# A change to a kernel

A Trainium2 kernel in raw Bass. Each change is traced through the code before it is run; then its result is given, and at the end why.

## The inputs

From the reference program:

~~~python
D_MODEL = 1024
BATCH = 1
SEQ = 512
DEPTH = 2
GRID_W = 64
CTX_LEN = 256
N_MOD = 9
D_FF = 2816
MACARON = 0.5
A_HEADS = 8
QK_NOPE = 64
QK_ROPE = 32
V_DIM = 64
Q_RANK = 384
KV_RANK = 256
A_WIDTH = A_HEADS * V_DIM
ATTN_SCALE = 1.0 / math.sqrt(QK_NOPE + QK_ROPE)
ROPE_BASE = 10000.0
Q_BLOCK = 128
CHUNK = 128
B_GROUPS = 4
B_GROUP_CH = 128
B_WIDTH = B_GROUPS * B_GROUP_CH
OFF_KV = Q_RANK
OFF_KR = Q_RANK + KV_RANK
OFF_B = OFF_KR + QK_ROPE
IN_E = OFF_B + 2 * B_WIDTH
CONV_W = 31
LN_EPS = 1e-5
RMS_EPS = 1e-6
ALPHA = (2 * DEPTH) ** 0.25
BETA = (8 * DEPTH) ** -0.25
N_EVEN = (DEPTH + 1) // 2
N_ODD = DEPTH // 2
_first_inputs = first_inputs
_narrow_inputs = first_inputs
DEPTH_2 = 1
GLA_HEADS = 4
GLA_DK = 128
GLA_DV = 128
GLA_RANK = 16
GLA_TAU = 16.0
GLA_CHUNK = 16
DIL_PATTERNS = ((128, 1), (512, 4), (2048, 16))
DIL_GROUPS = 3
DIL_HEADS = 4
DIL_DH = 128
DIL_BLOCK = 128
N_GROUPS = 4
EXPERTS_PER_GROUP = 8
N_EXPERTS = N_GROUPS * EXPERTS_PER_GROUP
TOP_K = 2
def setup_inputs(seed=0):
    out = dict(first_inputs(seed))
    for name, value in second_inputs(seed + 1).items():
        if name != "x":
            out[name + "_2"] = value
    return out
def setup_inputs(seed=0):
    import zlib
    import numpy as np
    out = dict(_drawn_inputs(seed))
    spreads = {}
    factors = {'gla_out_norm_g_2': 3.579,
     'dil_q_norm_g_2': 8.0,
     'dil_k_norm_g_2': 8.0,
     'b_branch_gate_2': 8.0,
     'b_router_group_2': 6.793,
     'b_router_expert_2': 6.36,
     'norm2_g_2': 2.827}
    for name, (base, spread) in spreads.items():
        noise = np.random.default_rng([zlib.crc32(name.encode()), seed]).standard_normal(out[name].shape)
        drawn = base * np.exp(spread * noise) if base else spread * noise
        out[name] = jnp.asarray(drawn.astype(out[name].dtype))
    for name, factor in factors.items():
        out[name] = (out[name] * factor).astype(out[name].dtype)
    return out
~~~

## The kernel

This version passes the check below. Parts that the changes do not touch are left out, as marked.

~~~python
import math
from contextlib import ExitStack
import concourse.bass as bass
from concourse import mybir
P = 128
ACT = mybir.ActivationFunctionType
ALU = mybir.AluOpType
AXX = mybir.AxisListType.X
F32 = mybir.dt.float32
F32R = mybir.dt.float32r
U32 = mybir.dt.uint32
I32 = mybir.dt.int32
D = 1024
KD = D // P
S = 512
# ... lines 16 to 31 left out
TAPS = 31
# ... lines 33 to 35 left out
NCH = S // GC
GLA_TAU = 16.0
GROUPS = 3
EXPERTS = 32
EG = 8
NG = 4
# ... lines 42 to 47 stand in the diff
           ("dil_k_norm_g_2", 3), ("b_branch_gate_2", 16), ("norm2_g_2", 8)]
COLUMN = {}
_at = 0
for _name, _rows in VECTORS:
    COLUMN[_name] = _at
# ... lines 53 to 56 left out
    def sem(self, name):
        s = self.nc.alloc_semaphore(name)
        self.stage_sems.append(s)
        return s
# ... lines 61 to 64 left out
class Extra:
    def __init__(self, layer, first, count, conds, early=False):
        self.layer, self.first, self.count, self.conds, self.early = layer, first, count, conds, early
# ... lines 68 to 86 left out
class WeightRing:
    def __init__(self, ring, landed):
        self.ring, self.landed = ring, landed
        self.sections, self.total, self.issued, self.taken, self.entered = [], 0, 0, 0, 0
        self.used = {}
# ... lines 92 to 95 left out
        base, per, _, _, source = self.sections[n]
# ... lines 97 to 108 left out
    def issue(self, sp, upto):
        upto = min(upto, self.total)
        for n, (base, per, bodies, tail, _) in enumerate(self.sections):
# ... lines 112 to 133 left out
        base, per, bodies, tail, _ = self.sections[self.entered - 1]
# ... lines 135 to 157 left out
def sweep(w, cols=256):
    def source(view, i, r):
        n = w.shape[1]
        if isinstance(i, int):
            at = (SLOTS * i + r) * cols
            width = min(cols, n - at)
# ... lines 164 to 176 left out
        kk = 2 * (r - KD)
# ... lines 178 to 214 left out
        at = (1 - r % 2) * D + (r // 2) * 256 + i * 512
# ... lines 216 to 247 left out
def load_and_modulate(k, chosen, gate_rows):
    nc, a, W = k.nc, k.a, k.weights
    NT = T0 // P
    with ExitStack() as st:
        sb = lambda n, shape, dt=F32: st.enter_context(nc.sbuf_tensor(n, shape, dt))
        rows, vec = sb("token_rows", [P, NT, D]), sb("vector_rows", [P, COL_TILES, P])
        w_hi, w_lo = sb("ada_w_hi", [P, 2, SLOT], F32R), sb("ada_w_lo", [P, 2, SLOT], F32R)
        cond4 = sb("ada_cond", [P, KD, P], F32R)
        mrows = sb("ada_rows", [P, 2 * D])
        sem = lambda n: k.sem(f"ld_{n}")
        s_x = [sem(f"tokens{i}") for i in range(NT // 2)]
# ... lines 259 to 267 stand in the diff
        cols = half(6)[:, 0:144].rearrange("p (m w) -> p m w", w=2)
        turned = lambda j: half((4, 5, 7)[j % 3])
        FIRST = ("c", "c_ctx")
        COLUMNS = {KD + 1: (0, 6), KD + 2: (6, 11), KD + 3: (11, 16)}
        def x_part(j):
            t, h = divmod(j, 2)
            return k.X[:, 4 * h:4 * h + 4, t * P:(t + 1) * P], turned(j).rearrange("p (a b) -> p a b", a=4)
        @block.sync
        def _(sp):
            for name in FIRST:
                sp.dma_start(vec[COLUMN[name]:COLUMN[name] + KD, 0, :], k.flat[name]).then_inc(s_first, 16)
            sp.dma_start(k.ident[:], a["k_ident"]).then_inc(s_con, 16)
# ... lines 280 to 283 left out
        def _(pool):
# ... lines 285 to 289 left out
            for name, count in VECTORS:
                if name in FIRST:
                    continue
                done = 0
                while done < count:
                    row = COLUMN[name] + done
                    m = min(P - row % P, count - done)
                    pool.dma_start(vec[row % P:row % P + m, row // P, :], k.flat[name][done:done + m, :]).then_inc(s_vec, 16)
# ... lines 298 to 303 stand in the diff
                return pe.transpose(half(6)[:, at:at + P], vec[:, c, :], k.ident[:])
            def turn_tokens(j):
# ... lines 306 to 308 left out
                if j >= 3:
                    pe.wait_ge((s_xa, s_xd)[(j - 3) % 2], (j - 3) // 2 + 1)
                for c in range(4):
                    ins = pe.transpose(turned(j)[:, c * P:(c + 1) * P], rows[:, t, (4 * h + c) * P:(4 * h + c + 1) * P], k.ident[:])
                ins.then_inc(s_xt, 1)
            def product(n):
                for piece in range(2):
# ... lines 316 to 321 left out
                    ins.then_inc(s_done, 1)
            pe.wait_ge(s_con, 16)
            pe.wait_ge(s_first, 32)
            pe.transpose(half(6)[:, 512 - 2 * KD:512], vec[0:2 * KD, 0, :], k.ident[0:2 * KD, 0:2 * KD]).then_inc(s_vt, 1)
# ... lines 326 to 328 left out
            for n in range(FIRST_MOD):
# ... lines 330 to 341 left out
                if n == KD - 1:
                    pe.wait_ge(s_xa, NT)
                    pe.wait_ge(s_xd, NT)
                if n == KD + 1:
                    pe.wait_ge(s_row, 4)
                    pe.wait_ge(s_vc, 2)
                if n in COLUMNS:
                    for m in range(*COLUMNS[n]):
# ... lines 350 to 355 stand in the diff
                raw = W.take(act)
                for at in (0, 1024):
                    if n >= 2:
                        act.wait_ge(s_done, 2 * n - 3 + at // 1024)
                    act.activation(w_hi[:, n % 2, at:at + 1024], raw[:, at:at + 1024], ACT.Copy).then_inc(s_hi, 1)
# ... lines 361 to 363 left out
            act.wait_ge(s_pad, 1)
            act.activation(cond4[:, :, 0:2], k.cond[:].rearrange("p w k -> p k w"), ACT.Copy).then_inc(s_chi, 1)
            for j in range(0, 2 * NT, 2):
                act.wait_ge(s_xt, j + 1)
                act.activation(*x_part(j), ACT.Copy).then_inc(s_xa, 1)
            for n in range(FIRST_MOD):
                chunk_hi(n)
                if n == KD:
                    act.wait_ge(s_done, 2 * KD)
                    for r in (0, 2):
                        act.activation(mrows[:, 512 * r:512 * r + 512], half(r), ACT.Copy).then_inc(s_row, 1)
            act.wait_ge(s_done, 2 * FIRST_MOD)
            act.activation(gate_rows[:, 0:512], half(4), ACT.Copy).then_inc(s_gate, 1)
            act.wait_ge(s_gate, 1)
        @block.vector
        def _(dve):
            n = [0]
            link = lambda ins: chained(dve, s_ch, n, ins)
            def chunk_lo(c):
                for at in (0, 1024):
                    dve.wait_ge(s_hi, 2 * c + 1 + at // 1024)
# ... lines 385 to 422 left out
        for at, width in halves:
# ... lines 424 to 426 left out
def ffn_stage(k, name, l, s, idx, segments, extra=None, norm=None, gate=None):
    nc, W = k.nc, k.weights
    T = sum(n for _, _, n in segments)
# ... lines 430 to 433 left out
    with ExitStack() as st:
        sb = lambda n, shape, dt: st.enter_context(nc.sbuf_tensor(f"{name}_{n}", shape, dt))
        h_hi, h_lo = sb("h_hi", [P, KD, T], F32R), sb("h_lo", [P, KD, T], F32R)
        f_hi, f_lo = sb("hidden_hi", [P, FG, T], F32R), sb("hidden_lo", [P, FG, T], F32R)
        w_hi, w_lo = sb("weights_hi", [P, 2, SLOT], F32R), sb("weights_lo", [P, 2, SLOT], F32R)
        tmp = sb("swiglu", [P, 2, T], F32)
        sem = lambda n: k.sem(f"{name}_{n}")
        s_hi, s_lo, s_mod, s_xhi, s_xlo, s_tile, s_silu, s_mul, s_fhi, s_flo, s_scaled, s_add = (
# ... lines 442 to 444 left out
        s_acc, s_col, s_ch, s_sum = sem("modulation_sums"), sem("modulation_columns"), sem("chain"), sem("x_sum")
        s_gcol, s_gate = sem("gate_columns"), sem("gate_ready")
        A, conds = (extra.count, extra.conds) if extra else (0, 0)
        if extra:
            slots = 4 // conds
            acc = sb("modulation_acc", [P, slots, conds, 256], F32)
        cols = k.PS[3][:, T0:T0 + 144].rearrange("p (m w) -> p m w", w=2)
        block = st.enter_context(nc.Block())
        G, U, Y = k.PS[0:2], k.PS[2:4], k.PS[0:2]
# ... lines 454 to 471 left out
        def _(pe):
            def group(i, n):
                for c in range(n + 4):
# ... lines 475 to 490 left out
                    def step(b, kk):
# ... lines 492 to 518 left out
            def columns(i, n, steps):
# ... lines 520 to 661 left out
class Ledger:
    def __init__(self, k):
        self.sem = {n: [k.sem(f"norm_{n}{u}") for u in range(2)] for n in STEPS}
        self.chain, self.cols, self.rescaled, self.kept = (k.sem(f"norm_{n}") for n in ("chain", "columns", "rescaled", "kept"))
        self.done = {n: 0 for n in STEPS}
        self.norms, self.n_kept, self.n = 0, 0, [0]
class Boundary:
    def __init__(self, k, st, name, ledger, columns, bufs, operand, keeps=True, **changed):
        sb = lambda n: st.enter_context(k.nc.sbuf_tensor(f"{name}_{n}", [P, KD], F32))
        self.k, self.ledger, self.gain, self.shift, self.source = k, ledger, *columns, k.X
        self.h_hi, self.h_lo = operand
        self.R, self.ssq, self.sq, self.z = bufs
        self.A, self.B, self.AG, self.AB = (sb(n) for n in ("scale", "shift", "alpha_gain", "alpha_shift"))
        self.base = dict(ledger.done)
        for n, count in STEPS.items():
            ledger.done[n] += changed.get(n, count)
        ledger.norms += 1
        self.idle = dict(mean=0, var=0, lo=(0, 0))
        self.nth = ledger.norms
        self.kept_before = ledger.n_kept
        ledger.n_kept += KD if keeps else 0
# ... lines 683 to 690 left out
    def bank(self, u, m):
        r = 4 * u + m % 3
        return self.k.PS[r // 2][:, 512 * (r % 2):512 * (r % 2) + HALF]
    def sums(self, u):
# ... lines 695 to 721 left out
        self.inc(act.activation(R, R, ACT.Exp, scale=-0.5), "root", u)
# ... lines 723 to 741 left out
        self.inc(dve.tensor_tensor(self.ssq, self.sq[:, 0, :] if kk == 1 else self.ssq, self.sq[:, kk, :], ALU.add), "acc", u)
# ... lines 743 to 759 left out
        at = self.half(u)
# ... lines 761 to 787 left out
    def __init__(self, k, st, name, ledger, l, idx, ln, bufs, operand, bias=None):
        super().__init__(k, st, name, ledger, [k.col[:, COLUMN[n] + ln:COLUMN[n] + ln + KD] for n in ("ln_g", "ln_b")], bufs, operand)
        self.mod, self.idx, self.bias = k.mod[l], idx, bias
# ... lines 791 to 793 left out
        shift, scale = self.mod[:, 0, j:j + 8], self.mod[:, 0, j + 8:j + 16]
# ... lines 795 to 803 left out
class Activated(Boundary):
    def __init__(self, k, st, name, ledger, columns, bufs, operand):
        super().__init__(k, st, name, ledger, columns, bufs, operand, keeps=False, added=0, tiles=0)
        self.source = self.finished = None
# ... lines 808 to 814 left out
        for kk in range(KD):
# ... lines 816 to 826 left out
    def columns(self, dve):
# ... lines 828 to 840 left out
        at = self.half(u)
        self.inc(dve.tensor_tensor(self.h_lo[:, kk, at], self.z[:, kk % 4, :], self.h_hi[:, kk, at].bitcast(F32), ALU.subtract), "lo", u)
class Twice(Boundary):
    def __init__(self, k, st, name, ledger, columns, second_gain, bufs, operand):
        super().__init__(k, st, name, ledger, columns, bufs, operand, squared=2 * KD, var=2, rs=2, root=4, scaled=2 * KD)
        self.second_gain = second_gain
    def columns(self, dve):
# ... lines 848 to 864 left out
        for kk in range(KD):
# ... lines 866 to 882 left out
        at = self.half(u)
# ... lines 884 to 887 left out
        for kk in range(KD):
            dve.tensor_scalar(self.k.X[:, kk, 0:S], self.k.X[:, kk, 0:S], self.shift[:, kk:kk + 1], None, ALU.add).then_inc(self.ledger.kept, 1)
        self.wait_kept(dve)
HALF = S // 2
# ... lines 892 to 915 left out
class Ffn(Opening):
    def __init__(self, k, st, name, l, s, idx, extra, bufs, base):
        self.k, self.idx, self.extra, self.base, self.mod = k, idx, extra, base, k.mod[l]
        self.h_hi, self.h_lo, self.f_hi, self.f_lo, self.w_hi, self.w_lo, self.tmp, self.acc = bufs
        self.per = len(group_loads(FG, extra))
        self.A = extra.count if extra else 0
        assert self.per % SLOTS == 0
        sem = lambda n: k.sem(f"{name}_{n}")
        (self.s_hi, self.s_lo, self.s_mod, self.s_xhi, self.s_xlo, self.s_tile, self.s_silu, self.s_mul, self.s_fhi, self.s_flo, self.s_scaled,
         self.s_add) = (sem("weights_hi"), sem("weights_lo"), sem("modulated"), sem("h_hi"), sem("h_lo"), sem("tiles"), sem("silu"),
                        sem("product"), sem("hidden_hi"), sem("hidden_lo"), sem("scaled"), sem("added"))
        self.s_nrm, self.s_xn, self.s_acc, self.s_col, self.s_ch, self.s_sum = (
            sem("x_scaled"), sem("x_normed"), sem("modulation_sums"), sem("modulation_columns"), sem("chain"), sem("x_sum"))
        self.n = [0]
        self.cols = k.PS[3][:, T0:T0 + 144].rearrange("p (m w) -> p m w", w=2)
        self.loads = 2 + FGS * self.per + len(group_loads(FREST, extra))
# ... lines 932 to 953 left out
        before = sum(extras_of(n, self.extra)[:steps[0]])
# ... lines 955 to 970 left out
    def pe_chunk(self, pe, i, n, c, x_ready=None):
        k = self.k
        G, U, Y = k.PS[0:2], k.PS[2:4], k.PS[0:2]
# ... lines 974 to 977 left out
        bank = (Y if c >= n else U if c % 2 else G)
# ... lines 979 to 989 left out
        def step(b, kk):
# ... lines 991 to 1040 left out
    def act_gate(self, act, i, c, halves=False):
        k = self.k
        for b in range(2):
            f = 2 * (c // 2) + b
            tmp = self.tmp[:, b, :]
            if c % 2 == 0:
# ... lines 1047 to 1049 left out
                G = by_bank(k.PS[b]) if halves else k.PS[b][:, 0:S]
# ... lines 1051 to 1083 left out
    def dve_gate(self, dve, i, c, halves=False):
        k = self.k
        for b in range(2):
            f = 2 * (c // 2) + b
            tmp = self.tmp[:, b, :]
# ... lines 1089 to 1104 left out
        before = sum(extras_of(n, self.extra)[:c])
# ... lines 1106 to 1141 left out
        first = self.extra.first
# ... lines 1143 to 1148 left out
class Projection:
    def __init__(self, k, st, name, source, bufs, base):
        self.k, self.source, self.base = k, source, base
        self.x_hi, self.x_lo, self.w_hi, self.w_lo = bufs
        sem = lambda n: k.sem(f"{name}_{n}")
        self.s_xhi, self.s_xlo, self.s_hi, self.s_lo = sem("x_hi"), sem("x_lo"), sem("weights_hi"), sem("weights_lo")
        self.loads = 4
    PIECES = 2
# ... lines 1157 to 1164 left out
    def bank(self, nb, u, x):
        return self.k.PS[0][:, 512 * x + HALF * u:512 * x + HALF * u + HALF] if x < 2 else nb.bank(u, x)
# ... lines 1167 to 1188 left out
        for kk in range(KD):
# ... lines 1190 to 1201 left out
    def pe_rest(self, pe, nb, during):
        for u in range(2):
            for x in range(2, KD):
# ... lines 1205 to 1211 left out
                for kk in range(KD):
                    ins = split_product(pe, nb.bank(u, x), hi[:, kk, b * P:(b + 1) * P], lo[:, kk, b * P:(b + 1) * P],
                                        self.x_hi[:, kk, nb.half(u)], self.x_lo[:, kk, nb.half(u)], [(0, HALF)], kk == 0, kk == KD - 1)
                    if kk == KD - 1:
# ... lines 1216 to 1233 stand in the diff
        raw = self.k.weights.landed_at(act, self.base + c)
        if c >= 2:
            act.wait_ge(self.s_tile, 2 * (c - 2) + 2)
        act.activation(self.region(self.w_hi, c), raw, ACT.Copy).then_inc(self.s_hi, 1)
    def dve_lo(self, dve, i, c, n):
        dve.wait_ge(self.s_hi, c + 1)
        raw = self.k.weights.ring[:, (self.base + c) % SLOTS, :]
        dve.tensor_tensor(self.region(self.w_lo, c), raw, self.region(self.w_hi, c).bitcast(F32), ALU.subtract).then_inc(self.s_lo, 1)
    def pe_chunk(self, pe, c):
        hi, lo = (wide(self.region(w, c)) for w in (self.w_hi, self.w_lo))
        pe.wait_ge(self.s_lo, c + 1)
        for b in range(2):
            m = 2 * (c // 2) + b
            pe.wait_ge(self.s_gate if c % 2 == 0 else self.s_value, m - 1)
# ... lines 1248 to 1251 left out
    def bank(self, m):
        return self.k.PS[m % 4][:, 512:1024]
    def pe_taps(self, pe, m):
        pe.wait_ge(self.s_value, m + 1)
        if m == 0:
# ... lines 1257 to 1273 stand in the diff
            act.wait_ge(self.s_tile, 2 * c + b + 1)
            if m >= 2:
                act.wait_ge(self.s_value, m - 1)
            bank, out = (by_bank(self.k.PS[b]), split_halves(self.tmp[:, b, :])) if c == 0 else (self.k.PS[b][:, 0:S], self.tmp[:, b, :])
            act.activation(out, bank, ACT.Sigmoid, bias=self.bias(KD + m)).then_inc(self.s_gate, 1)
    def dve_values(self, dve, c):
        for b in range(2):
            m = 2 * (c // 2) + b
            dve.wait_ge(self.s_gate, m + 1)
# ... lines 1283 to 1286 left out
            dve.scalar_tensor_tensor(out, bank, self.bias(m), gates, ALU.add, ALU.mult).then_inc(self.s_value, 1)
    def pe_rest(self, pe):
        for q in range(4):
# ... lines 1290 to 1292 left out
            if q == 0:
                continue
            self.pe_taps(pe, 2 * q - 2)
            self.pe_taps(pe, 2 * q - 1)
# ... lines 1297 to 1328 stand in the diff
                else:
                    dve.wait_ge(self.s_acc, last[m])
                    ins = dve.scalar_tensor_tensor(out, x, self.wdw(w * KD + m), out, ALU.mult, ALU.add)
                ins.then_inc(self.s_acc, 1)
                self.n_acc += 1
                last[m] = self.n_acc
            during(step)
# ... lines 1336 to 1347 stand in the diff
                    self.dve_lo(dve, 0, 2 * q + 4, 0)
# ... lines 1349 to 1354 stand in the diff
                self.dve_values(dve, 2 * q + 3)
        self.dve_out(dve, (6,))
        between()
        self.dve_out(dve, (7,))
class Halves:
    ORDER = ((0, 1, 2, 3), (1, 2, 0, 3))
    def __init__(self, k, st, name, bufs, spare, base):
        self.k, self.base, self.spare = k, base, spare
        self.h_hi, self.h_lo, self.w_hi, self.w_lo = bufs
        sem = lambda n: k.sem(f"{name}_{n}")
        self.s_hi, self.s_lo = ([sem(f"{n}{c}") for c in range(4)] for n in ("weights_hi", "weights_lo"))
        self.loads = 4
        self.order = [[2 * c + b for c in self.ORDER[u] for b in range(2)] for u in range(2)]
    def sync(self, sp):
# ... lines 1369 to 1375 stand in the diff
        raw = self.k.weights.landed_at(act, self.base + c)
        act.activation(self.region(0, c), raw, ACT.Copy).then_inc(self.s_hi[c], 1)
    def chunk_lo(self, eng, c):
        eng.wait_ge(self.s_hi[c], 1)
        raw = self.k.weights.ring[:, (self.base + c) % SLOTS, :]
        eng.tensor_tensor(self.region(1, c), raw, self.region(0, c).bitcast(F32), ALU.subtract).then_inc(self.s_lo[c], 1)
    def pe_half(self, pe, before, nb, u, during):
        for j, c in enumerate(self.ORDER[u]):
            pe.wait_ge(self.s_lo[c], 1)
            hi, lo = (wide(self.region(part, c)) for part in range(2))
            def step(b, kk):
# ... lines 1387 to 1407 left out
class Gates(Opening):
    def __init__(self, k, st, name, bufs, base, out):
        self.k, self.base, self.out = k, base, out
        self.h_hi, self.h_lo, self.w_hi, self.w_lo = bufs
        sem = lambda n: k.sem(f"{name}_{n}")
        self.s_hi, self.s_lo, self.s_tile, self.s_out = sem("weights_hi"), sem("weights_lo"), sem("tiles"), sem("gates")
        self.loads = 2
# ... lines 1415 to 1429 left out
    for kk in range(KD):
# ... lines 1431 to 1437 left out
    for kk in range(KD):
# ... lines 1439 to 1442 left out
class Crossing:
    def __init__(self, nb, gate, order, bank, following, first=0, done=None, free=(4, 6), sums=(3, 4, 1), adds=None):
        self.nb, self.gate, self.order, self.bank, self.following, self.first = nb, gate, order, bank, following, first
        self.done, self.free = first if done is None else done, free
        self.mean_at, self.var_tile, self.var_at = sums
        self.adds = adds or dict(mean=[0], centre={4: [1]}, var=[2, 3], sweep={0: [4], 1: [5], 2: [6], 4: [7]})
# ... lines 1449 to 1465 left out
        for kk in range(KD):
# ... lines 1467 to 1472 left out
        for kk in range(KD):
# ... lines 1474 to 1477 left out
        for kk in range(KD):
# ... lines 1479 to 1482 left out
        for kk in range(KD):
            nb.act_square(act, 1, kk)
        nb.act_root(act, 1)
        for kk in range(KD):
# ... lines 1487 to 1536 left out
        for kk in range(KD):
# ... lines 1538 to 1541 left out
        for kk in range(KD):
# ... lines 1543 to 1546 left out
        for kk in range(KD):
# ... lines 1548 to 1550 left out
        for kk in range(KD):
            nb.act_square_again(act, 1, kk)
        nb.act_root(act, 1, 1)
        for kk in range(KD):
# ... lines 1555 to 1558 left out
        for kk in range(KD):
# ... lines 1560 to 1563 left out
        for kk in range(4):
# ... lines 1565 to 1573 left out
        for kk in range(KD):
# ... lines 1575 to 1577 left out
class Activation(Crossing):
    def __init__(self, nb, following, after):
        self.nb, self.following, self.after, self.order = nb, following, after, [list(range(KD))] * 2
# ... lines 1581 to 1597 left out
        for kk in range(KD):
            nb.act_square(act, 0, kk)
        nb.act_root(act, 0)
        for kk in range(KD):
            nb.act_hi(act, 0, kk)
        self.following.act_chunk(act, 2)
        for kk in range(KD):
# ... lines 1605 to 1607 left out
        for kk in range(KD):
            nb.act_hi(act, 1, kk)
    def dve(self, dve):
        nb, after = self.nb, self.after
        nb.dve_last_sum(dve, 0, self.order[0])
        nb.dve_last_sum(dve, 1, self.order[1])
        for kk in range(KD):
# ... lines 1615 to 1621 left out
        centre_and_square(dve, nb, 1, early({3: (0, 1), 7: (2,)}))
        nb.dve_rs(dve, 1)
# ... lines 1624 to 1630 stand in the diff
        sb = lambda n, shape, dt=F32: st.enter_context(nc.sbuf_tensor(f"trunk_{n}", shape, dt))
        source = room[:, 0:KD * S].rearrange("p (k t) -> p k t", k=KD)
        h_hi, h_lo = operand
        w_hi, w_lo = sb("weights_hi", [P, 3 * SLOT], F32R), sb("weights_lo", [P, 3 * SLOT], F32R)
        tmp, acc = sb("swiglu", [P, 2, S]), sb("modulation_acc", [P, 4, 256])
        norm_bufs = sb("rstd", [P, S]), k.x_sum[:, S:S + HALF], k.X[:, :, S:S + HALF], sb("scaled", [P, 4, HALF])
        ledger = Ledger(k)
        at = [W.taken]
# ... lines 1639 to 1651 left out
        n11.idle.update(mean=5, lo=(4, 0))
        n12 = Twice(k, st, "n12", ledger, (of_col("ln_g", 40), of_col("ln_b", 40)), norm_columns(k, "norm1_g_2"), norm_bufs, operand)
        n12.idle["lo"] = (20, 15)
        with ExitStack() as hidden:
# ... lines 1656 to 1669 stand in the diff
        cn.source, cn.finished = conv_out, conv.s_out
        by_m = [list(range(KD))] * 2
        by_tail = [[2 * t + b for t in ORDER[u] for b in range(2)] for u in range(2)]
        gate = lambda l, idx: lambda m: k.mod[l][:, 0, 24 * idx + 16 + m:24 * idx + 17 + m]
        to_one = Crossing(n01, gate(0, 1), by_m, lambda u, x: out.bank(n01, u, x), one, first=2, sums=(4, 4, 6),
                          adds=dict(mean=[], centre={4: [2]}, var=[3], sweep={0: [4], 1: [5], 2: [6], 4: [7]}))
        to_two = Crossing(n02, gate(0, 2), by_tail, n02.bank, two)
        to_conv = Crossing(n10, gate(1, 0), by_tail, n10.bank, conv)
# ... lines 1678 to 1688 left out
        def _(pool):
            to_one.pool(pool)
            to_two.pool(pool)
            for edge in (conv.Y[:, :, 0:PAD], conv.Y[:, :, PAD + S:]):
                pool.memset(edge, 0.0).then_inc(conv.s_edges, 1)
# ... lines 1694 to 1699 stand in the diff
        @block.tensor
        def _(pe):
# ... lines 1702 to 1726 left out
            pe.wait_ge(last.s_out, 1)
            idle_products(k, pe, k.PS[0], 5)
        @block.scalar
        def _(act):
# ... lines 1731 to 1745 left out
                stage.act_group(act, FGS, FREST, tail=True)
                over.act(act)
            through(one, to_two)
            through(two, to_conv)
            conv.act_rest(act, lambda kk: n10.act_keep(act, kk))
            back.act_chunk(act, 0)
            act.wait_ge(conv.s_tile, 14)
            back.act_chunk(act, 1)
            to_back.act(act)
            to_three.act(act)
# ... lines 1756 to 1799 left out
    before = k.X[:, 0, 0:T] if m == 1 else k.x_sum[:, 0:T]
    dve.tensor_tensor(k.x_sum[:, 0:T], before, k.X[:, m, 0:T], ALU.add).then_inc(done, 1)
class Job:
    def __init__(self, pe, act=None, dve=None, chunk=None):
        self.pe, self.act, self.dve, self.chunk = pe, act, dve, chunk
class InputNorm:
    def __init__(self, k, st, segments, z, squares, idx):
        sb = lambda n, shape: st.enter_context(k.nc.sbuf_tensor(f"n00_{n}", shape, F32))
        self.k, self.segments, self.z, self.idx = k, segments, z, idx
        self.sq, self.ssq, self.R = *squares, sb("rstd", [P, T0])
        self.A, self.B = sb("scale", [P, 2, KD]), sb("shift", [P, 2, KD])
        self.AG, self.AB = sb("alpha_gain", [P, KD]), sb("alpha_shift", [P, KD])
        sem = lambda n: k.sem(f"n00_{n}")
        (self.s_mean, self.s_cen, self.s_sq, self.s_var, self.s_rs, self.s_root, self.s_cols, self.s_z, self.s_rescaled, self.s_chain,
         self.s_acc) = (
            sem("mean"), sem("centred"), sem("squared"), sem("var"), sem("rs"), sem("root"), sem("columns"), sem("scaled"), sem("rescaled"),
            sem("chain"), sem("square_sums"))
        self.mu, self.var = k.PS[0][:, 0:T0], k.PS[1][:, 0:T0]
# ... lines 1818 to 1823 left out
        for at, n in halves:
# ... lines 1825 to 1827 left out
        for kk in range(KD):
# ... lines 1829 to 1837 left out
        for kk in range(KD):
# ... lines 1839 to 1849 left out
        for i, (which, at, n, kk) in enumerate(self.steps()):
            act.wait_ge(self.s_z, i + 1)
            act.activation(x_hi[:, kk, at:at + n], self.z[:, kk % 2, at:at + n], ACT.Identity, bias=self.B[:, which, kk:kk + 1]).then_inc(done, 1)
    def dve_columns(self, dve):
        n = [0]
        link = lambda ins: chained(dve, self.s_chain, n, ins)
        gain, shift = (self.k.col[:, COLUMN[x]:COLUMN[x] + KD] for x in ("ln_g", "ln_b"))
        j = 24 * self.idx
        for which, _, _ in self.segments:
            of = lambda at: self.k.mod[0][:, which, at:at + KD]
            dve.tensor_tensor(self.A[:, which, :], gain, of(j + 8), ALU.mult)
            link(dve.tensor_tensor(self.B[:, which, :], shift, of(j + 8), ALU.mult))
            dve.tensor_tensor(self.B[:, which, :], self.B[:, which, :], of(j), ALU.add)
        dve.tensor_scalar(self.AG[:], gain, ALPHA, None, ALU.mult)
        link(dve.tensor_scalar(self.AB[:], shift, ALPHA, None, ALU.mult))
        dve.sem_inc(self.s_cols, 1)
    def dve_centre(self, dve):
        dve.wait_ge(self.s_mean, 1)
        for kk in range(KD):
# ... lines 1869 to 1880 left out
        which, at, n, kk = self.steps()[i]
# ... lines 1882 to 1886 left out
        for i, (which, at, n, kk) in enumerate(self.steps()):
# ... lines 1888 to 1897 left out
        for kk in range(KD):
# ... lines 1899 to 1902 left out
class Parts:
    def __init__(self, k, st, name, *sources, width=S, norm=None, ready=None, loaded=None):
        sb = lambda n, shape: st.enter_context(k.nc.sbuf_tensor(f"{name}_{n}", shape, F32R))
        self.width, self.norm = width, norm
        self.w_hi, self.w_lo = sb("w_hi", [P, 2, SLOT]), sb("w_lo", [P, 2, SLOT])
        self.tiles, self.rhs, self.rows, self.cols = [], [], [], []
        self.loads, self.ready = [], ready or loaded
        if ready:
            self.rhs.append((*ready, 0))
        if loaded:
            parts = [sb(f"h_{n}", [P, KD, width]) for n in ("hi", "lo")]
            self.rhs.append((*parts, 0))
            for kk in range(0, KD, 2):
                self.loads += [(kk // 2, part[:, kk:kk + 2, :], src[:, kk:kk + 2, :]) for part, src in zip(parts, loaded)]
        for n, (x, kt) in enumerate(sources):
            hi, lo = sb(f"x{n}_hi", [P, kt, width]), sb(f"x{n}_lo", [P, kt, width])
            self.rhs.append((hi, lo, len(self.tiles)))
            for kk in range(kt):
                if len(x.shape) == 4:
                    halves = lambda part: part[:, kk, :].rearrange("p (u t) -> p u t", u=2)
                    self.tiles.append((x[:, kk, :, :], halves(hi), halves(lo)))
                else:
                    self.tiles.append((x[:, kk, 0:width], hi[:, kk, :], lo[:, kk, :]))
# ... lines 1926 to 1951 left out
    def narrow_product(self, chunk, col=0, width=S):
# ... lines 1953 to 1962 left out
    def token_jobs(self, dve, act=lambda t: None):
# ... lines 1964 to 1972 left out
        def part(t):
# ... lines 1974 to 1985 left out
    PIECES = 2
# ... lines 1987 to 1992 left out
    def pieces(self, chunk):
        size = self.cols[chunk] * self.rows[chunk]
        n = size // self.PIECES
        return [slice(n * x, n * x + n) for x in range(self.PIECES)] if chunk == 0 else [slice(0, size)]
    def product(self, chunk, m, source=0, first=False, width=S):
        x_hi, x_lo, at = self.rhs[source]
# ... lines 1999 to 2022 left out
        sem = lambda n: k.sem(f"{name}_{n}")
        s = Core()
        s.out, s.act, s.dve, s.chain, s.load, s.pool = (
            sem("products"), sem("act"), sem("dve"), sem("chain"), sem("load"), sem("pool"))
# ... lines 2027 to 2390 left out
def latent_attention(k, QT, KT, V, AB, P_hi, P_lo):
# ... lines 2392 to 2394 left out
    with ExitStack() as st:
# ... lines 2396 to 2404 left out
        T = lambda n: k.PS[2][:, 512 * (n % 2):512 * (n % 2) + 512]
# ... lines 2406 to 2533 left out
def second_block(k, room, out, stop):
    nc = k.nc
    k.h_dram = [nc.dram_tensor(f"normed_input{i}", (P, KD, S), F32R).ap() for i in range(2)]
    with ExitStack() as st:
        R, OG = (room[:, at:at + GH * S].rearrange("p (h t) -> p h t", h=GH) for at in (0, GH * S))
        with ExitStack() as early:
            alibi_room = early.enter_context(nc.sbuf_tensor("alibi_room", [P, 2 * KD * S], F32))
        with ExitStack() as inner:
            operand = [inner.enter_context(nc.sbuf_tensor(f"operand_{n}", [P, KD, S], F32R)) for n in ("hi", "lo")]
# ... lines 2543 to 2569 left out
    def __init__(self, sb):
        N = GH * NCH
        self.one = sb("decay_of_chunk", [P, N])
        self.before = {g: sb(f"decay_before_in_{g}", [P, N]) for g in self.LEVELS}
        self.behind = {g: sb(f"decay_behind_in_{g}", [P, N]) for g in self.LEVELS}
        self.whole = {g: sb(f"decay_of_{g}", [P, N // g]) for g in self.LEVELS}
# ... lines 2576 to 2691 left out
    def __init__(self, k, OG):
        self.k, self.first, self.OG = k, None, OG
        self.s_sum, self.s_ln, self.s_exp, self.s_gated, self.s_done = (k.sem(f"gs_{n}") for n in ("sums", "logs", "roots", "gated", "scaled"))
# ... lines 2695 to 2911 left out
def dilated_scores(k, dil, shared, OA):
# ... lines 2913 to 2918 left out
    with ExitStack() as st:
# ... lines 2920 to 2934 left out
        T = lambda j: k.PS[2][:, 512 * (j % 2):512 * (j % 2) + 512]
# ... lines 2936 to 3113 left out
def project_and_route(k, MX, XR, XG, gates, last_gates, pairs, ids, tokens):
# ... lines 3115 to 3117 left out
    with ExitStack() as st:
# ... lines 3119 to 3154 left out
        PIECES = 2
# ... lines 3156 to 3384 left out
def experts(k, XR, XG, pairs, ids, tokens, gates, last_gates, out):
    nc = k.nc
    raw, landed = k.raw, k.raw_landed
    with ExitStack() as st:
# ... lines 3389 to 3397 left out
        s_hi, s_lo, s_mm, s_xt, s_xh, s_xl, s_silu, s_he, s_ht, s_hh, s_hl, s_ya = (
# ... lines 3399 to 3415 left out
        XP, G, U, Y, HP = k.PS[0], k.PS[1][:, 0:512], k.PS[1][:, 512:1024], k.PS[2], k.PS[3][:, 0:512]
# ... lines 3417 to 3492 left out
        def _(pe):
# ... lines 3494 to 3532 left out
            def step(m, u, more=True):
# ... lines 3534 to 3581 left out
        def _(act):
# ... lines 3583 to 3610 left out
            def step(m, u, more=True):
# ... lines 3612 to 3651 left out
        def _(dve):
# ... lines 3653 to 3672 left out
            def step(m, u, more=True):
# ... lines 3674 to 3725 left out
def build(nc, a, out, stop=None):
# ... lines 3727 to 3729 left out
    k.flat = {
# ... lines 3731 to 3733 left out
        "o_w_dw": flat(a["o_w_dw"], "o w (k p) -> (o w k) p"),
# ... lines 3735 to 3737 left out
        if name not in k.flat:
            k.flat[name] = flat(a[name], "o (k p) -> (o k) p")
# ... lines 3740 to 3745 stand in the diff
        k.b_mod = lambda l: k.col[:, COLUMN["b_mod"] + 72 * l:COLUMN["b_mod"] + 72 * l + 72]
        k.cond = sb("cond", [P, 2, KD])
        k.cond2 = sb("conv_bias", [P, KD])
        k.X = sb("X", [P, KD, T0])
        k.x_sum = sb("x_sum", [P, T0])
        ring = sb("weight_ring", [P, SLOTS, SLOT])
        k.PS = [st.enter_context(nc.psum_tensor(f"banks{i}", [P, 1024], F32)) for i in range(4)]
        landed = [st.enter_context(nc.semaphore(f"weights_landed{i}")) for i in range(SLOTS)]
# ... lines 3754 to 3757 left out
        with ExitStack() as first:
            chosen = first.enter_context(nc.sbuf_tensor("ada_chosen", [P, 2], F32))
            gate_rows = first.enter_context(nc.sbuf_tensor("ada_gate_rows", [P, D], F32))
# ... lines 3761 to 3820 left out
~~~

## The check

Each version is built for the chip and then run in the instruction-level simulator with its race detector on. The run must end, and the outputs must be finite and agree with the reference within bounds. A version can fail by a data race, a semaphore race, a deadlock, NaN or inf, wrong values, a read of memory that it has not written, or a refusal by the build. The simulator fills memory that was never written with NaN and refuses most reads of bytes that still belong to an earlier tile. The race detector takes semaphore waits and drains, with what follows from them, as order. Queue order serves between TensorE's matmuls and transposes, except in the row-tile case below; on another engine it does not order a compute instruction's write after an earlier compute instruction's read, whatever the distance. It also counts as data races, when nothing orders them, two engines on one PSUM bank and 32-partition quadrant, reads included; two matmuls from different row tiles of one tiling mode into one bank and quadrant; and two Pool instructions in which different Q7 cores both read or both write the same 16 partitions, the cores being counted from each operand's start partition. A wait on an engine's compute instruction covers its earlier compute instructions. Most reads of SBUF or PSUM bytes last written under another tensor's name are refused, padding included.

## Change 1, to the kernel above

~~~diff
--- before.py
+++ after.py
@@ -42,6 +42,7 @@
 DE = 512
 SLOTS = 4
 SLOT = 2048
+BLOCK = 32
 VECTORS = [("c", 8), ("c_ctx", 8), ("b_mod", 144), ("ln_g", 48), ("ln_b", 48), ("e_q_norm", 3), ("e_kv_norm", 2),
            ("o_b_pw1", 16), ("o_w_dw", 8 * TAPS), ("o_b_dw", 8), ("o_ln_g", 8), ("o_ln_b", 8), ("o_b_out", 8),
            ("norm1_g_2", 8), ("b_gla_a_2", 4), ("gla_out_norm_g_2", 1), ("dil_q_norm_g_2", 3),
@@ -259,9 +260,9 @@
         s_con, s_first, s_vec, s_zero, s_clear, s_vt, s_vc, s_silu, s_chi, s_clo = (
             sem("consts"), sem("first_vectors"), sem("vectors"), sem("vector_zeros"), sem("cleared"), sem("vectors_turned"),
             sem("vectors_copied"), sem("silu"), sem("cond_hi"), sem("cond_lo"))
-        s_hi, s_lo, s_done, s_xt, s_xa, s_xd, s_row, s_gate, s_cols, s_ch, s_pad = (
+        s_hi, s_lo, s_done, s_xt, s_xa, s_xd, s_row, s_gate, s_cols, s_ch, s_pad, s_fold = (
             sem("w_hi"), sem("w_lo"), sem("products"), sem("x_turned"), sem("x_copied_act"), sem("x_copied_dve"), sem("mod_rows"),
-            sem("gate_rows"), sem("mod_columns"), sem("chain"), sem("cond_padded"))
+            sem("gate_rows"), sem("mod_columns"), sem("chain"), sem("cond_padded"), sem("fold"))
         block = st.enter_context(nc.Block())
         base = W.taken
         half = lambda r: k.PS[r // 2][:, 512 * (r % 2):512 * (r % 2) + 512]
@@ -298,6 +299,9 @@
                     done += m
                     n += 1
             k.n_vec = n
+            pool.wait_ge(s_con, 16)
+            for i in range(0, P, BLOCK):
+                pool.tensor_copy(k.fold[i:i + BLOCK, :], k.ident[i:i + BLOCK, i:i + BLOCK]).then_inc(s_fold, 1)
         @block.tensor
         def _(pe):
             def turn_vectors(c, at):
@@ -350,6 +354,7 @@
                         ins = pe.matmul(cols[:, m, :], mrows[0:34, m * P:(m + 1) * P], chosen[0:34, :], start=True, stop=True)
                     ins.then_inc(s_cols, 1)
             pe.wait_ge(s_clear, 2)
+            pe.wait_ge(s_fold, P // BLOCK)
         @block.scalar
         def _(act):
             def chunk_hi(n):
@@ -1216,18 +1221,19 @@
                         nb.inc(ins, "tiles", u)
                     during(u, x, kk)
 class Convolution(Opening):
-    def __init__(self, k, st, name, bufs, base, Y, out, tmp, diag):
-        self.k, self.base, self.Y, self.out, self.tmp, self.diag = k, base, Y, out, tmp, diag
+    def __init__(self, k, st, name, bufs, base, Y, out, tmp, shifted, taps, columns):
+        self.k, self.base, self.Y, self.out, self.tmp = k, base, Y, out, tmp
+        self.shifted, self.taps, self.columns = shifted, taps, columns
         self.h_hi, self.h_lo, self.w_hi, self.w_lo = bufs
         sem = lambda n: k.sem(f"{name}_{n}")
         self.s_hi, self.s_lo, self.s_tile, self.s_gate, self.s_value, self.s_edges = (
             sem("weights_hi"), sem("weights_lo"), sem("tiles"), sem("gates"), sem("values"), sem("edges"))
-        self.s_diag, self.s_tap, self.s_acc, self.s_out = sem("diagonals"), sem("taps"), sem("sums"), sem("convolved")
+        self.s_spread, self.s_diag, self.s_tap, self.s_acc, self.s_out = (
+            sem("tap_columns"), sem("diagonals"), sem("taps"), sem("sums"), sem("convolved"))
+        self.s_shift = [sem(f"shifted{i}") for i in range(3)]
         self.loads = 8
         self.bias, self.wdw, self.bdw = (norm_columns(k, n) for n in ("o_b_pw1", "o_w_dw", "o_b_dw"))
         self.n_acc = 0
-        self.first_diag = [sum(ON_PE[:m]) for m in range(KD + 1)]
-        self.n_diag = 0
     def sync(self, sp):
         self.k.weights.ahead(sp, lambda i, r: (self.s_lo, 4 * i + r + 1))
     def act_hi(self, act, i, c, n):
@@ -1257,17 +1263,42 @@
             pe.wait_ge(self.s_edges, 2)
         if m >= 4:
             pe.wait_ge(self.s_out, m - 3)
-        for w in range(ON_PE[m]):
-            n = self.first_diag[m] + w
-            pe.wait_ge(self.s_diag, n + 1)
-            pe.matmul(self.bank(m), self.diag[:, n % 8, :], self.Y[:, m, w:w + S], start=w == 0, stop=w == ON_PE[m] - 1).then_inc(self.s_tap, 1)
-    def act_diagonals(self, act, upto):
-        for n in range(self.n_diag, upto):
-            m = max(j for j in range(KD) if self.first_diag[j] <= n)
-            if n >= 8:
-                act.wait_ge(self.s_tap, n - 7)
-            act.activation(self.diag[:, n % 8, :], self.k.ident[:], ACT.Copy, scale=self.wdw((n - self.first_diag[m]) * KD + m)).then_inc(self.s_diag, 1)
-        self.n_diag = upto
+        pe.wait_ge(self.s_diag, m + 1)
+        pe.wait_ge(self.s_shift[m % 3], (m // 3 + 1) * 16 * STACK * STACK)
+        for g in range(GROUPS_ON_PE[m]):
+            for b in range(STACK):
+                ins = pe.matmul(self.bank(m)[b * BLOCK:(b + 1) * BLOCK], self.tap(m, b, g), self.shifted[m % 3][b][:, STACK * g:STACK * g + S],
+                                start=g == 0, stop=g == GROUPS_ON_PE[m] - 1)
+        ins.then_inc(self.s_tap, 1)
+    def tap(self, m, b, g):
+        n = b * MAX_GROUPS + g
+        return self.taps[:, 4 * (m % 2) + n // 8, BLOCK * (n % 8):BLOCK * (n % 8) + BLOCK]
+    def act_shifts(self, act, m):
+        if m == 0:
+            act.wait_ge(self.s_edges, 2)
+        act.wait_ge(self.s_value, m + 1)
+        if m >= 3:
+            act.wait_ge(self.s_tap, m - 2)
+        width = S + STACK * (GROUPS_ON_PE[m] - 1)
+        for b in range(STACK):
+            for j in range(STACK):
+                act.dma_start(self.shifted[m % 3][b][j * BLOCK:(j + 1) * BLOCK, 0:width],
+                              self.Y[b * BLOCK:(b + 1) * BLOCK, m, j:j + width]).then_inc(self.s_shift[m % 3], 16)
+    def dve_columns(self, dve):
+        first = COLUMN["o_w_dw"]
+        of_taps = self.k.col[:, first:first + STACK * MAX_GROUPS * KD].rearrange("p (g j m) -> p j m g", j=STACK, m=KD)
+        for b in range(STACK):
+            for j in range(STACK):
+                dve.tensor_copy(self.columns[j * BLOCK:(j + 1) * BLOCK, :, b, :], of_taps[b * BLOCK:(b + 1) * BLOCK, j, :, :]).then_inc(self.s_spread, 1)
+    def pool_taps(self, pool, m):
+        if m == 0:
+            pool.wait_ge(self.s_spread, STACK * STACK)
+        if m >= 2:
+            pool.wait_ge(self.s_tap, m - 1)
+        for b in range(STACK):
+            for g in range(GROUPS_ON_PE[m]):
+                ins = pool.tensor_scalar(self.tap(m, b, g), self.k.fold[:], self.columns[:, m, b, g:g + 1], 0.0, ALU.mult, ALU.add)
+        ins.then_inc(self.s_diag, 1)
     def act_gates(self, act, c):
         for b in range(2):
             m = 2 * (c // 2) + b
@@ -1297,32 +1328,30 @@
         self.pe_taps(pe, 6)
         self.pe_taps(pe, 7)
     def act_rest(self, act, keep):
-        upto = lambda m: self.first_diag[m]
         self.act_hi(act, 0, 2, 0)
         self.act_gates(act, 0)
         self.act_hi(act, 0, 3, 0)
+        for m in (0, 1):
+            self.act_shifts(act, m)
         for q in range(1, 4):
             if q < 3:
                 self.act_hi(act, 0, 2 * q + 2, 0)
             self.act_gates(act, 2 * q)
-            self.act_diagonals(act, min(upto(2 * q - 2) + 8, upto(2 * q)))
             if q < 3:
                 self.act_hi(act, 0, 2 * q + 3, 0)
-            self.act_diagonals(act, upto(2 * q))
+            for m in (2 * q, 2 * q + 1):
+                self.act_shifts(act, m)
             for kk in (range(4 * q - 4, 4 * q) if q < 3 else ()):
                 keep(kk)
-        self.act_diagonals(act, upto(KD))
     def dve_taps(self, dve, q, during):
         pair = (2 * q, 2 * q + 1)
         if q == 0:
             dve.wait_ge(self.s_edges, 2)
         dve.wait_ge(self.s_value, 2 * q + 2)
         last = {}
-        for step in range(TAPS - min(ON_PE[m] for m in pair)):
+        for step in range(TAPS - STACK * GROUPS_ON_PE[2 * q]):
             for m in pair:
-                w = ON_PE[m] + step
-                if w >= TAPS:
-                    continue
+                w = STACK * GROUPS_ON_PE[m] + step
                 x, out = self.Y[:, m, w:w + S], self.out[:, m, 0:S]
                 if step == 0:
                     ins = dve.tensor_scalar(out, x, self.wdw(w * KD + m), self.bdw(m), ALU.mult, ALU.add)
@@ -1336,12 +1365,13 @@
         dve.wait_ge(self.s_acc, self.n_acc)
     def dve_out(self, dve, tiles):
         for m in tiles:
-            dve.wait_ge(self.s_tap, self.first_diag[m + 1])
+            dve.wait_ge(self.s_tap, m + 1)
             dve.tensor_tensor(self.out[:, m, 0:S], self.bank(m), self.out[:, m, 0:S], ALU.add).then_inc(self.s_out, 1)
     def dve_rest(self, dve, between):
         self.dve_lo(dve, 0, 2, 0)
         self.dve_values(dve, 1)
         self.dve_lo(dve, 0, 3, 0)
+        self.dve_columns(dve)
         for q in range(4):
             def during(step):
                 if step == 4 and q < 2:
@@ -1349,6 +1379,8 @@
                 if step == 8 and q:
                     self.dve_out(dve, (2 * q - 2, 2 * q - 1))
             self.dve_taps(dve, q, during)
+            if q == 3:
+                self.dve_out(dve, (4, 5))
             if q < 2:
                 self.dve_lo(dve, 0, 2 * q + 5, 0)
             if q < 3:
@@ -1369,7 +1401,7 @@
         self.k.weights.ahead(sp, lambda i, r: (self.s_lo[r], 1))
     def region(self, part, c):
         if c == 3:
-            return self.spare[part][:]
+            return self.spare[part]
         at = SLOT * (2, 0, 1)[c]
         return (self.w_hi, self.w_lo)[part][:, at:at + SLOT]
     def act_chunk(self, act, c):
@@ -1624,7 +1656,10 @@
         self.following.chunk_lo(dve, 3)
         after.dve_add(dve, 0, 3)
         scale_and_split(dve, nb, 1, early({1: (4,), 5: (5,)}))
-ON_PE = (10, 10, 11, 11, 11, 11, 12, 12)
+STACK = P // BLOCK
+GROUPS_ON_PE = (4, 4, 4, 4, 4, 4, 7, 7)
+MAX_GROUPS = 7
+SHIFTED = S + STACK * (MAX_GROUPS - 1)
 def trunk(k, room, operand, gates):
     nc, W = k.nc, k.weights
     with ExitStack() as st:
@@ -1656,14 +1691,21 @@
             f_hi, f_lo = (hidden.enter_context(nc.sbuf_tensor(f"trunk_{n}", [P, FG, S], F32R)) for n in ("hidden_hi", "hidden_lo"))
         with ExitStack() as convolved:
             conv_out = convolved.enter_context(nc.sbuf_tensor("trunk_convolved", [P, KD, S], F32))
-            spare = [convolved.enter_context(nc.sbuf_tensor(f"trunk_spare{i}", [P, SLOT], F32R)) for i in range(2)]
+            both = convolved.enter_context(nc.sbuf_tensor("trunk_spare", [P, 2 * SLOT], F32R))
+            spare = [both[:, SLOT * i:SLOT * i + SLOT] for i in range(2)]
+        pieces = lambda x, n, at=0: [x[:, at + SHIFTED * i:at + SHIFTED * i + SHIFTED].bitcast(F32) for i in range(n)]
+        in_spare, in_hi, in_lo = pieces(both, 7), pieces(w_hi, 3, 2 * SLOT), pieces(w_lo, 1, 2 * SLOT)
+        acc_row = acc[:].rearrange("p a b -> p (a b)")
+        n_columns = KD * STACK * MAX_GROUPS
+        shifted = [in_spare[0:4], in_spare[4:7] + in_lo, in_hi + [acc_row[:, n_columns:n_columns + SHIFTED]]]
+        columns = acc_row[:, 0:n_columns].rearrange("p (m b g) -> p m b g", m=KD, b=STACK)
         bufs = (h_hi, h_lo, f_hi, f_lo, w_hi, w_lo, tmp, acc)
         in_bufs = (h_hi, h_lo, w_hi, w_lo)
         out = base(Projection(k, st, "e_out", source, in_bufs, at[-1]))
         one = base(Ffn(k, st, "f01", 0, 1, 2, MOD_IN_F01, bufs, at[-1]))
         two = base(Ffn(k, st, "f10", 1, 0, 0, MOD_IN_F10, bufs, at[-1]))
         conv = base(Convolution(k, st, "c_in", in_bufs, at[-1], room[:].rearrange("p (k t) -> p k t", k=KD), conv_out, tmp,
-                                acc[:].rearrange("p a (b c) -> p (a b) c", c=P)))
+                                shifted, k.X[:, :, S:S + HALF], columns))
         back = base(Halves(k, st, "c_out", in_bufs, spare, at[-1]))
         three = base(Ffn(k, st, "f11", 1, 1, 2, None, bufs, at[-1]))
         last = base(Gates(k, st, "g_gates", in_bufs, at[-1], gates))
@@ -1694,6 +1736,11 @@
             to_conv.pool_sums(pool)
             for kk in range(KD):
                 n10.pool_rescale(pool, kk)
+                if kk == 3:
+                    conv.pool_taps(pool, 0)
+                    conv.pool_taps(pool, 1)
+            for m in range(2, KD):
+                conv.pool_taps(pool, m)
             to_back.pool(pool)
             to_three.pool(pool)
             to_last.pool_sums(pool)
@@ -3740,6 +3787,7 @@
     with ExitStack() as st:
         sb = lambda n, shape, dt=F32: st.enter_context(nc.sbuf_tensor(n, shape, dt))
         k.ident, k.ones = sb("ident", [P, P]), sb("ones", [P, P])
+        k.fold = sb("fold", [P, BLOCK])
         k.rms_eps = sb("rms_eps", [P, 1])
         k.col = sb("col", [P, COL_TILES * P])
         k.mod = [sb(f"mod{l}", [P, 2, 72]) for l in range(2)]
~~~

### Trace

1. Hunks in order.
 - `BLOCK = 32`; new semaphore `s_fold`.
 - Pool copies four diagonal blocks of `k.ident` into `k.fold` [128, 32], and PE waits for 4.
 - `Convolution` loses `diag`. It gains `shifted`, `taps`, `columns`, `s_spread` and three `s_shift`.
 - `pe_taps` uses 32-column matmuls into quadrants of `bank(m)`.
 - ACT issues the shift DMAs, DVE spreads the tap columns and Pool builds the taps.
 - `act_rest`, `dve_taps`, `dve_out` and `dve_rest` are changed to match; `Halves.region` returns `self.spare[part]` without `[:]`.
 - `GROUPS_ON_PE` replaces `ON_PE`.
 - `trunk` carves the shifted buffers from `trunk_spare`, `w_hi`, `w_lo` and `acc`, and the taps from `k.X[:, :, S:S+HALF]`.
 - Pool calls are interleaved with the rescales; `k.fold` is allocated (128 bytes per partition).

2. Is `fold` written before it is read? `pool.wait_ge(s_con, 16)` covers the `ident` DMA, the same count PE already uses. The copies go to partitions 0, 32, 64 and 96, each on its own two Q7 cores. PE waits `s_fold` 4 within the block, and Pool reads `fold` only in the later trunk block. Written under its own name, so this is sound.

3. Is the arithmetic right? Output channel 32b+i needs the sum over w of weight[w] times Y[32b+i, t+w]. `shifted[b]` row 32j+i holds Y[32b+i, x+j], and the slice begins at 4g, giving w = 4g+j. `tap` row 32j+i carries `columns[..., m, b, g]`. The DVE copy takes that from `col` partition 32b+i under "(g j m)", index (4g+j)*8+m, which matches `wdw(w * KD + m)`. The fold matrix is 1 where the row modulo 32 equals the column. PE covers 16 or 28 taps; DVE runs 15 or 3 steps from w=16 or w=28. The total is 31 in each case.

4. Bounds. For G=7, width = 512+24 = 536 = `SHIFTED`, and j=3 reads up to 539 of 542 columns of Y (31 taps imply a pad of 15). `both`: 7*536 = 3752 of 4096. `w_hi`: 4096+1608 = 5704 of 6144. `acc`: 224+536 = 760 of 1024. Taps: n reaches 27, row 4*(m%2)+3, column 96..127. All fit.

5. PSUM. Each b writes its own quadrant with `start=g == 0`. By the Trainium skill's PSUM page, the zero region is bank times the quadrants written, so interleaved groups do not clear each other's bits. They are column tiles over one full row span, not different row tiles. The final increment sits on the last matmul, and matmuls complete in order. The accumulation holds.

6. Shift semaphore counts. Tile m posts 16 DMAs of 16, hence 256. PE waits 256 for m=0..2, 512 for m=3..5, 768 for m=6,7. Tile m+3 is issued only after `s_tap` reaches m+1, that is after tile m has consumed its full count. Partial completions therefore cannot mix. DMA sources wait on `s_value` m+1 and `s_edges` 2.

7. Deadlock at q=1? ACT issues high parts 4 and 5 before shifts 2 and 3. Shift 3 waits `s_tap` 1, PE's tile 0, which needs Pool's first taps. Pool needs `s_spread` 16, posted by DVE before its q=0 taps. Pool tile 2 waits `s_tap` 1. At q=3 DVE has only steps 0..2, so the step-8 output never fires; the added `self.dve_out(dve, (4, 5))` replaces it, and PE tile 7 gets its `s_out` 4 from the step-8 output of q=2. No cycle appears.

8. Do the taps collide with the norm's squares, which share `k.X[:, :, S:S+HALF]`? Pool starts after `s_spread`, which DVE posts after the convolution's third and fourth chunks. The intermediate norm lines are left out, so nothing is found there. Reuse between tiles m and m-2 is held by `pool.wait_ge(self.s_tap, m - 1)`.

9. Who else writes the borrowed weight space during the convolution? The borrowed part begins at 2*SLOT = 4096 in both `w_hi` and `w_lo`. The convolution's `act_hi` waits on products two chunks back, consistent with two regions below 4096. But `Halves.region` gives `at = SLOT * (2, 0, 1)[c]`, so chunk 0 of `back` occupies 4096..6143, exactly where `in_hi` and `in_lo` lie.

10. When does ACT write it? After `conv.act_rest` comes `back.act_chunk(act, 0)`, with no wait but `landed_at`. The next line, `act.wait_ge(conv.s_tile, 14)`, guards only chunk 1. The last waits in `act_rest` are for q=3: shift 6 waits `s_tap` 4 (tiles 0..3 done); shift 7 waits `s_value` 8 and `s_tap` 5 (tiles 0..4 done). Tile 5 uses `shifted[2]`, whose b=0,1,2 pieces are `in_hi` in `w_hi[:, 4096:5704]`. PE issues tile 5 right after tile 4, whose completion gave `s_tap` 5.

11. Might another wait cover tile 5? The ring load behind back's chunk 0 depends on `s_lo` of an earlier convolution chunk (slot reuse four back), which does not follow tile 5. `s_value` 8 needs the convolution's products, which PE issues before taps 4 and 5 in `pe_rest`. `keep` is not called at q=3. Pool's and DVE's waits on `s_tap` 6 are not waited on by ACT before the write. So ACT's 2048-column activation into `w_hi` at 4096 has no order against tile 5's 28-minus-12 = 16 matmuls (G=4, four blocks) reading those bytes. The old code kept its diagonals in `acc`, so this early write was harmless there.

12. `w_lo` too: tile 7's b=3 piece is `in_lo` at 4096, and `chunk_lo(…, 0)` writes it. Where that is called (perhaps in `between`) is left out, so it is not counted.

13. Weighing. Shapes, weights, counts and PSUM groups hold. The unordered pair, ACT's `back.act_chunk(act, 0)` write against PE's tile 5 read of `in_hi`, exists on every schedule and can really overlap, since ACT needs only a short DMA issue after tile 4 ends. Wrong sums would be a consequence, but the race detector should meet it first. The forecast is a data race on `trunk_weights_hi`.

Verdict before the run: it fails with a data race (chance of passing: 8 in 100).

### Result

The version failed with a data race.

~~~text
RaceCondition: Single-core race (core 0)
WRITE(trunk_weights_hi) without proper synchronization with prior op READ(trunk_weights_hi) which is PE instruction #9039, but this WRITE is only synchronized with PE instructions through #9037.
Prior Instruction I-12814 :  PE Matmult out=[dt.float32@banks1_set+33280:[[1024, 32], [1, 512]]] in=[dt.float32@trunk_weights_hi_set+4632:[[6144, 128], [1, 512]], dt.float32@X_set+3808:[[6144, 128], [1, 32]]] start_tensor_calc=True stop_tensor_calc=False tile_size=(128, 32) tile_position=(0, 32) 
Current Instruction I-16551 : ACT Activation wait:S[weights_landed0]>=800 out=[dt.float32r@trunk_weights_hi_set+4096:[[6144, 128], [1, 2048]]] in=[dt.float32@weight_ring_set:[[8192, 128], [1, 2048]], 0, 1, 0] func=ActivationFunctionType.Copy  update:S[c_out_weights_hi0]++1
~~~

## Trying a fix

Steps 9 to 11 found this: offset 4632 is `in_hi[1]`, tile 5's b=1 first matmul, against ACT's write at 4096. Waiting before `back.act_chunk(act, 0)` for `conv.s_tap` 8, not 6, also orders step 12's low part, through `s_hi[0]`, after tile 7.

~~~diff
--- before.py
+++ after.py
@@ -1796,4 +1796,5 @@
             through(two, to_conv)
             conv.act_rest(act, lambda kk: n10.act_keep(act, kk))
+            act.wait_ge(conv.s_tap, KD)
             back.act_chunk(act, 0)
             act.wait_ge(conv.s_tile, 14)
~~~

All eight tap groups have finished when ACT writes the borrowed space, and `chunk_lo` follows through `s_hi[0]`. Tiles 6 and 7 need `s_out` 4, Pool's taps and shifts that ACT has already issued, none of which needs chunk 0, so no deadlock is visible. The remaining risk is a hidden second fault, likely where the taps share space with the norm's squares in left-out lines. Chance of passing: 83 in 100.

The patched version passed the check.

The run confirms the added order and shows no second fault in the simulator; the patched version was not run on a chip. The wait cures the fault but orders more than the reported pair needs: `conv.s_tap` 6 would cover ACT's write, so the overlap of chunk 0's high copy with tiles 6 and 7 is given up. With 6 alone, the low part's write would have no order after tile 7 through `s_hi[0]`, and tile 7 reads `in_lo`. Putting `in_lo` in `shifted[2]` and the `acc` piece in `shifted[1]` would keep tile 7 off `w_lo`, so that 6 would serve both parts; without a wait for tile 5 that swap leaves the reported pair unordered. No run tested whether the low part raced.

## Why change 1 failed

The rule that decides the case comes from the code and the check: a write on one engine needs an order, by semaphore waits or drains, after the earlier read on another engine, and `landed_at` gives none for the taps.

A chip would be exposed too: the Trainium skill's architecture page says engines are ordered only by semaphores, so weights could overwrite operands still to be read (not run). In the original kernel the same call was harmless, since the diagonals lay in `acc`.

The trace in hindsight. Steps 9 and 10 hold and decided it, with step 11's finding that no other wait covers tile 5.

Step 11's "16 matmuls (G=4, four blocks) reading those bytes" is false: b=3 reads the `acc` piece, so 3*4 = 12 read `w_hi`. Step 2's "each on its own two Q7 cores" is false: cores are counted from each operand's start partition, so all four copies use the first two, on disjoint partitions.

Step 8 stayed open because the norm lines are left out, and step 9's claim about the convolution's regions is an inference. Step 4 inferred Y's 542 columns. Step 12's `w_lo` doubt depends on where `chunk_lo` of chunk 0 is called, which is left out; in the patched version tile 7 still reads there, but `chunk_lo` of chunk 0 now follows it through ACT's wait. The failing result confirms only the `w_hi` pair.

To carry over. When scratch is moved into the unused part of a weight buffer, find the next stage's first write to those columns and check that the writing engine's waits, directly or through another engine, cover the last tile reading them, not just the tile before it.
